# A change to a kernel

A Trainium2 kernel in raw Bass. Each change is traced through the code before it is run; then its result is given, and at the end why.

## The inputs

From the reference program:

~~~python
D_MODEL = 1024
BATCH = 1
SEQ = 256
DEPTH = 2
DEC_BATCH = 1
DEC_SEQ = 32
PAST_LEN = 512
CHUNK = 64
PLE_DIM = 256
MLA_HEADS = 8
NOPE_DIM = 64
ROPE_DIM = 32
V_DIM = 64
Q_LORA = 384
KV_LORA = 256
ROPE_THETA = 10000.0
Q_BLOCK = 128
ATTN_SCALE = (NOPE_DIM + ROPE_DIM) ** -0.5
HG_HEADS = 4
HG_DK = 128
HG_DV = 128
HG_FDIM = HG_HEADS * HG_DK
HG_IDIM = HG_HEADS * HG_DV
HG_BLOCK = 16
N_GROUPS = 4
EXPERTS_PER_GROUP = 8
N_EXPERTS = N_GROUPS * EXPERTS_PER_GROUP
TOP_K = 2
D_EXPERT = 512
MOE_BLOCK = 128
DN_ALPHA = (2 * DEPTH) ** 0.25
DN_BETA = (8 * DEPTH) ** -0.25
EPS = 1e-6
SPLITS = (Q_LORA, KV_LORA, ROPE_DIM, HG_FDIM, HG_FDIM, HG_IDIM, HG_IDIM, D_MODEL, D_MODEL)
D_IN = Q_LORA + KV_LORA + ROPE_DIM + 2 * HG_FDIM + 2 * HG_IDIM + 2 * D_MODEL
kernel_name = 'hybrid_mla_hgrn2_hmoe_stream_step'
~~~

The reference program's inputs, by name, type and shape:

~~~text
x_prompt: float32 [1, 256, 1024]
x_sample: float32 [1, 32, 1024]
p_prompt: float32 [2, 1, 256, 256]
p_sample: float32 [2, 1, 32, 256]
cache_ckv: float32 [2, 1, 512, 256]
cache_krope: float32 [2, 1, 512, 32]
state_hgrn: float32 [2, 1, 4, 128, 128]
ln0_g: float32 [1024]
ln0_b: float32 [1024]
w_in: float32 [2, 1024, 4768]
q_norm: float32 [2, 384]
w_uq: float32 [2, 384, 768]
kv_norm: float32 [2, 256]
w_uk: float32 [2, 256, 8, 64]
w_uv: float32 [2, 256, 8, 64]
hg_lb: float32 [2, 512]
hg_norm: float32 [2, 512]
w_br_a: float32 [2, 512, 1024]
w_br_b: float32 [2, 512, 1024]
w_out: float32 [2, 1024, 1024]
ln1_g: float32 [2, 1024]
ln1_b: float32 [2, 1024]
w_router_group: float32 [2, 1024, 4]
w_router_expert: float32 [2, 1024, 32]
w_e_gate: float32 [2, 32, 1024, 512]
w_e_up: float32 [2, 32, 1024, 512]
w_e_down: float32 [2, 32, 512, 1024]
w_ple: float32 [2, 256, 1024]
w_ple_gate: float32 [2, 1024, 1024]
ln2_g: float32 [2, 1024]
ln2_b: float32 [2, 1024]
~~~

## The kernel

This version passes the check below. Parts that the changes do not touch are left out, as marked.

~~~python
import numpy as np
import concourse.bass as bass
from concourse import mybir
from contextlib import ExitStack
F32 = mybir.dt.float32
I32 = mybir.dt.int32
U32 = mybir.dt.uint32
ALU = mybir.AluOpType
ACT = mybir.ActivationFunctionType
AX = mybir.AxisListType
D = 1024
SEQ, DEC, PAST = 256, 32, 512
DEPTH = 2
CHUNK = 64
HEADS, NOPE, ROPE, VDIM = 8, 64, 32, 64
QK = NOPE + ROPE
QL, KVL = 384, 256
# ... lines 18 to 21 left out
ALPHA = (2 * DEPTH) ** 0.25
# ... lines 23 to 25 left out
P = 128
NT = [128, 128, 32]
T0 = [0, 128, 256]
T = 288
# ... lines 30 to 35 stand in the diff
C_END = C_ROPE + 3 * 64
def constants():
# ... lines 38 to 56 left out
    for i in range(3):
        pos = (np.arange(P) + (T0[i] if i < 2 else PAST)).astype(np.float32)
# ... lines 59 to 62 left out
def mask_rows():
    r = np.zeros((2, 2, SEQ), np.float32)
    for i in range(2):
        r[0, i, 2 * i * CHUNK:(2 * i + 1) * CHUNK] = 1.0
# ... lines 67 to 78 stand in the diff
    out += [("pl",)]
    out += [("pg", j, h) for j in range(2) for h in range(2)]
    return out
PIECES = weight_pieces()
MOE_PIECES = [(w, h, e) for w in ("eg", "eu", "ed") for h in range(2) for e in range(QUAD)]
LAYER_PIECES = len(PIECES) + QUADS * len(MOE_PIECES)
OFF = dict(cq=(0, 384), kv=(384, 672), f=(672, 1184), q=(1184, 1696), i=(1696, 2208), g=(2208, 2720),
# ... lines 86 to 105 stand in the diff
        for h in range(HH):
            if h < HH - 1:
                j += [("E", t, h + 1, b) for b in range(SUM_BANKS[t])]
            j += [("A", t, h, b) for b in range(SUM_BANKS[t])]
# ... lines 110 to 120 stand in the diff
    j += [("pT", t) for t in range(3)]
# ... lines 122 to 140 left out
        for layer in range(DEPTH):
# ... lines 142 to 153 left out
    def number(self, key, g=0):
        return self.at[key][0] + 1 + (g * len(MOE_JOBS) if key[1] == "moe" else 0)
    def bank(self, key):
        return self.at[key][1]
    def uses(self, key, g=0):
        return self.at[key][2] + (g * self.moe_uses[self.at[key][1]] if key[1] == "moe" else 0)
class Steps:
    def __init__(self, eng, sem):
        self.eng, self.sem, self.n, self.per, self.g = eng, sem, 0, 0, None
    def step(self, ins):
        self.n += 1
        ins.then_inc(self.sem, 1)
        self.eng.wait_ge(self.sem, self.n if self.g is None else self.n + self.g * self.per)
    def enter(self, per):
        self.per, self.first = per, self.n
    def leave(self, turns):
        assert self.n - self.first == self.per, (self.n - self.first, self.per)
        self.n, self.g = self.first + turns * self.per, None
def last_use(key):
    name = key[0]
    if name in ("cq", "kv", "f", "q", "i", "g"):
# ... lines 175 to 177 left out
    if name in ("uk", "uv"):
# ... lines 179 to 185 stand in the diff
          ln0_g, ln0_b, w_in, q_norm, w_uq, kv_norm, w_uk, w_uv, hg_lb, hg_norm,
# ... lines 187 to 191 left out
    with ctx:
        def sb(name, cols, dt=F32):
            return ctx.enter_context(nc.sbuf_tensor(name, [P, cols], dt))
        def sem(name):
            return ctx.enter_context(nc.semaphore(name))
        ring = sb("ring", RING * SLOT)
        cst = sb("cst", C_END)
        x = sb("x_sb", 3 * D)[:, :].rearrange("p (t d) -> p t d", t=3)
        xT = sb("xT", 8 * T)[:, :].rearrange("p (c t) -> p c t", c=8)
        lnw = sb("lnw", 2 * D)[:, :].rearrange("p (k d) -> p k d", k=2)
# ... lines 202 to 208 left out
        def carve(start, *shape):
            n = int(np.prod(shape))
            assert start + n <= 22112
            a = arena[:, start:start + n]
            if len(shape) == 2:
                return a.rearrange("p (a b) -> p a b", a=shape[0])
            if len(shape) == 3:
                return a.rearrange("p (a b c) -> p a b c", a=shape[0], b=shape[1])
            return a
        cq = carve(0, 3, QL)
# ... lines 219 to 224 left out
        Y = 4320
# ... lines 226 to 228 left out
        ckvT = carve(Y + 3072, 2, T)
# ... lines 230 to 236 left out
        cT = carve(Y, 2, KEYS)
# ... lines 238 to 241 left out
        AT = Z + 1952
        aT = carve(AT, 4, T)
        H = AT + 1152
        lf = carve(H, 3, 512)
        hk = carve(H + 1536, 3, 512)
        hq = carve(H + 3072, 3, 512)
        hv = carve(H + 4608, 3, 512)
        hg = carve(H + 6144, 3, 512)
# ... lines 250 to 257 left out
        oT = carve(10240, 4, T)
# ... lines 259 to 266 stand in the diff
        pT = carve(3840, 2, T)
# ... lines 268 to 283 left out
        extra_w = [carve(13312 + i * SLOT, SLOT) for i in range(QUAD)]
        cst_c = cst[:, :]
# ... lines 286 to 291 stand in the diff
        suf = cst[:, C_SUF:C_SUF + P]
# ... lines 293 to 306 left out
        oss = sm[:, 96:108]
# ... lines 308 to 314 stand in the diff
        consts_in = sem("consts_in")
# ... lines 316 to 318 left out
        lnw_in = sem("lnw_in")
# ... lines 320 to 345 left out
        att_out = sem("att_out")
# ... lines 347 to 353 stand in the diff
        route_v = sem("route_v")
# ... lines 355 to 370 left out
        def job_done(eng, key, g=0):
            eng.wait_ge(matmuls_done, book.number(key, g))
        def job_read(eng, key, g=0):
            eng.wait_ge(bank_emptied[book.bank(key)], book.uses(key, g) + 1)
# ... lines 375 to 377 left out
        def emptied(ins, key):
            return ins.then_inc(bank_emptied[book.bank(key)], 1)
        def bank(key):
            return banks[book.bank(key)]
        def further_passes(eng, layer, turn, body, each_pass=None):
            eng.wait_ge(counts_out, layer + 1)
            fullest = eng.value_load(counts[0:1, 0:1], min_val=0, max_val=T)
            with eng.If(fullest > CAP):
                with eng.Fori(1, MAX_PASS) as k:
                    if each_pass:
                        each_pass()
                    with eng.Fori(0, QUADS) as g:
                        tokens = eng.value_load(counts[0:1, bass.ds(g + 1, 1)], min_val=0, max_val=T)
                        with eng.If(tokens > k * CAP):
                            body(g, eng.snap(turn))
                            eng.reg_add(turn, turn, 1)
# ... lines 394 to 399 left out
            return b[:, 0:4 * step].rearrange("p (c t) -> p c t", c=4)[:, :, 0:NT[t]]
# ... lines 401 to 407 stand in the diff
            shape[axis] = n
            return a.broadcast_to(shape)
        @block.sync
        def _(sp):
            def wait_used(n, g=0):
                layer, k = divmod(n, LAYER_PIECES)
                if k < len(PIECES):
                    job_done(sp, (layer,) + last_use(PIECES[k]))
                    return
                quad, i = divmod(k - len(PIECES), len(MOE_PIECES))
                w, h, _ = MOE_PIECES[i]
                if h == 0:
                    order = ("eg", "eu", "ed").index(w) + 1
                    sp.wait_ge(halves_used, 3 * (QUADS * layer + quad) + order + g * 3)
# ... lines 422 to 431 stand in the diff
            sp.dma_start(lnw[:, 0, :], ln0_g.partition_broadcast(P)).then_inc(ln0_in, 16)
            sp.dma_start(lnw[:, 1, :], ln0_b.partition_broadcast(P)).then_inc(ln0_in, 16)
            sp.dma_start(ident, consts[:, C_ID:C_ID + P]).then_inc(ident_in, 16)
            for layer in range(DEPTH):
                win = w_in[layer].rearrange("(p c) n -> p c n", c=8)
                for key in PIECES:
                    n = piece_number(layer, key)
                    name = key[0]
                    if n == RING // 2:
                        sp.dma_start(cst_c[:, C_ID + P:C_END], consts[:, C_ID + P:C_END]).then_inc(consts_in, 16)
                    if name in ("cq", "kv", "f", "q", "i", "g"):
                        a, b = OFF[name]
                        load(n, 4, b - a, win[:, 4 * key[1]:4 * key[1] + 4, a:b])
                    elif name in ("ga", "gb"):
# ... lines 446 to 467 left out
                with sp.Fori(0, QUADS - 1) as g:
                    for i, (w, h, e) in enumerate(MOE_PIECES):
                        src = experts[w][bass.ds(g * QUAD + (QUAD + e), 1), :, h, :].rearrange("e p n -> p e n")
                        load(first + len(MOE_PIECES) + i, 1, SLOT, src, g)
        @block.gpsimd
        def _(pool):
# ... lines 474 to 476 left out
            def load_ln(k, g_row, b_row):
                pool.wait_ge(ln_out, 3 * k)
                pool.dma_start(lnw[:, 0, :], g_row.partition_broadcast(P)).then_inc(lnw_in, 16)
                pool.dma_start(lnw[:, 1, :], b_row.partition_broadcast(P)).then_inc(lnw_in, 16)
            for layer in range(DEPTH):
# ... lines 482 to 495 left out
                for t in range(3):
                    job_read(pool, (layer, "kv", t))
                    dst = ckv_p[layer, 0, T0[t]:T0[t] + P, :] if t < 2 else ckv_s[layer, 0]
                    pool.dma_start(dst, ckv[0:NT[t], t, :]).then_inc(stored, 16)
                    pool.wait_ge(kr_out, 3 * layer + t + 1)
                    dst = krope_p[layer, 0, T0[t]:T0[t] + P, :] if t < 2 else krope_s[layer, 0]
                    pool.dma_start(dst, krp[0:NT[t], t, NOPE:QK]).then_inc(stored, 16)
# ... lines 503 to 506 left out
                job_read(pool, (layer, "aTs"))
                pool.memset(state[0][:, :, :], 0.0).then_inc(zeroed, 1)
                pool.dma_start(state[1][:, :, :], state_hgrn[layer, 0].rearrange("h k v -> k h v")).then_inc(state_in, 16)
                for i in range(2):
                    job_read(pool, (layer, "Sn", 1 + i))
                    dst = (state_p if i == 0 else state_s)[layer, 0].rearrange("h k v -> k h v")
                    pool.dma_start(dst, state[i][:, :, :]).then_inc(stored, 16)
                job_read(pool, (layer, "oT", 2))
# ... lines 515 to 521 stand in the diff
            pool.wait_ge(ln_out, 3 * (1 + 2 * DEPTH))
            for t in range(3):
                dst = y_prompt[0, T0[t]:T0[t] + P, :] if t < 2 else y_sample[0]
                pool.dma_start(dst, x[0:NT[t], t, :]).then_inc(stored, 16)
            pool.wait_ge(stored, 16 * (8 * DEPTH + 3))
        @block.tensor
        def _(pe):
            def open_bank(key, g=0):
                if book.at[key][2]:
# ... lines 531 to 538 stand in the diff
                return pe.matmul(out, lhsT, rhs, start=first, stop=last, skip_group_check=True)
            def project(layer, key, tiles, lhs, width, names, blocks=4):
                ns = [piece_number(layer, nm) for nm in names]
                for n in ns:
                    arrived(n)
                for t in tiles:
                    b = open_bank((layer,) + key + (t,))
                    k = 0
                    for n in ns:
                        w = slot(n)[:, 0:blocks * width].rearrange("p (c n) -> p c n", c=blocks)
                        for c in range(blocks):
                            first, last = k == 0, k == blocks * len(ns) - 1
                            tokens = lhs[:, k, T0[t]:T0[t] + NT[t]]
                            if t == 2 and width == 512:
                                for cols, out in cuts(b, t):
                                    ins = mm(out, tokens, w[:, c, cols], first, last)
                            else:
                                ins = mm(b[0:NT[t], 0:width], tokens, w[:, c, :], first, last)
                            k += 1
                    done(ins)
            def transposes(layer, key, parts, wait=None):
                b = open_bank((layer,) + key)
                for a, m, src in parts:
                    ins = pe.transpose(b[0:m, a:a + src.shape[0]], src, ident[0:src.shape[0], 0:src.shape[0]])
                done(ins)
            turn = pe.alloc_register("pe_turn")
            pe.reg_mov(turn, 0)
# ... lines 566 to 568 left out
            for layer in range(DEPTH):
# ... lines 570 to 573 left out
                for t in range(3):
                    for h in range(2):
# ... lines 576 to 582 stand in the diff
                    job_read(pe, (layer, "cq", t))
                    pe.wait_ge(kr_out, 3 * layer + t + 1)
                    n = NT[t]
                    transposes(layer, ("cT", t), [(c * P, P, cq[0:n, t, c:QL:3]) for c in range(3)]
                               + [(3 * P, QK, krp[0:n, t, :])])
# ... lines 588 to 594 stand in the diff
                    n = piece_number(layer, ("uq", h))
                    arrived(n)
                    w = slot(n)[:, 0:1152].rearrange("p (c n) -> p c n", c=3)
                    for t in range(3):
                        b = open_bank((layer, "uq", t, h))
                        for c in range(3):
                            ins = mm(b[0:NT[t], 0:384], cqT[:, c, T0[t]:T0[t] + NT[t]], w[:, c, :], c == 0, c == 2)
# ... lines 602 to 630 left out
                for i in range(2):
                    nkeys = P * (i + 1)
                    per = 512 // nkeys
                    for h in range(2):
                        job_read(pe, (layer, "qT", i, h))
                    for n in range(HEADS // per):
                        b = open_bank((layer, "S", i, n))
                        for k in range(per):
                            h = n * per + k
# ... lines 640 to 646 stand in the diff
                            transposes(layer, ("PT", i, kt, h),
# ... lines 648 to 662 left out
                for k in range(4):
                    transposes(layer, ("cc", k), [(c * P, P, cache[:, k, c:KVL:2]) for c in range(2)] + [(256, QK, krc[:, k, :])])
                combined("i", (2,))
# ... lines 666 to 671 stand in the diff
                b = open_bank((layer, "ql"))
# ... lines 673 to 676 left out
                for k in range(4):
                    job_read(pe, (layer, "cc", k))
                job_read(pe, (layer, "ql"))
                qs = qTs[0:QK, :, :].rearrange("p h q -> p (h q)")
                for r in range(2):
                    b = open_bank((layer, "ss", r))
                    for c in range(2):
                        mm(b[:, 0:PAST], qlatT[:, c, r * P:(r + 1) * P], cT[:, c, 0:PAST], c == 0, False)
                    done(mm(b[:, 0:PAST], qs[:, r * P:(r + 1) * P], kcT[0:QK, 0:PAST], False, True))
                b = open_bank((layer, "ss", 2))
                for r in range(2):
                    for c in range(2):
# ... lines 689 to 695 stand in the diff
                    parts = []
                    for kt in tiles:
# ... lines 698 to 704 stand in the diff
                for c in range(2):
# ... lines 706 to 709 left out
                combined("g", (2,))
                job_read(pe, (layer, "lat"))
                b = open_bank((layer, "aTs"))
# ... lines 713 to 728 left out
                def begin_tile(t):
# ... lines 730 to 732 left out
                    pe.wait_ge(lf_out, 3 * layer + t + 1)
# ... lines 734 to 741 stand in the diff
                    lo = FIRST_LEVEL[t]
# ... lines 743 to 771 left out
                    for h in range(HH):
                        c = slice(h * DK, (h + 1) * DK)
                        mm(b[0:n, c], att[0:n, h, 0:n], hv[0:n, t, c], True, False)
# ... lines 775 to 778 left out
                    for h in range(HH):
                        c = slice(h * DK, (h + 1) * DK)
                        ins = mm(b[:, c], hk[0:n, t, c], hv[0:n, t, c], True, True)
# ... lines 782 to 790 stand in the diff
                    job_read(pe, (layer, "oT", t))
# ... lines 792 to 798 stand in the diff
                    pe.wait_ge(mg_out, 6 * layer + 4 + t)
                    for h in range(2):
                        if t < 2:
                            parts = [((c % 4) * P, P, mg[:, t, c * P:(c + 1) * P]) for c in range(4 * h, 4 * h + 4)]
                        else:
                            parts = [(0, P, mg[:, t, h * P:(h + 1) * P])]
                        transposes(layer, ("mT", t, h), parts)
# ... lines 806 to 808 left out
                for t in range(3):
                    for h in range(2):
                        job_read(pe, (layer, "mT", t, h))
# ... lines 812 to 869 left out
                pe.wait_ge(sel_out, (QUADS + 1) * layer + 1)
# ... lines 871 to 875 left out
                with pe.Fori(0, QUADS) as g:
# ... lines 877 to 892 left out
                    pe.wait_ge(sel_out, (QUADS + 1) * layer + 2 + g)
# ... lines 894 to 965 left out
        def _(act):
# ... lines 967 to 976 left out
            def read_x(key_name, layer, dst):
                for t in range(3):
# ... lines 979 to 981 left out
                    src = transposed(bank(key), t, key_name == "mT")
                    emptied(act.copy(dst[:, 0:4, T0[t]:T0[t] + n], src), key)
            turn = act.alloc_register("act_turn")
# ... lines 985 to 987 left out
            for layer in range(DEPTH):
# ... lines 989 to 1008 left out
                if layer == 1:
                    act.wait_ge(lb_v, 1)
                    step(act.activation(one_mlb, ln_lb, ACT.Sigmoid, scale=-1.0))
# ... lines 1012 to 1014 left out
                    for t in range(3):
                        act.wait_ge(f_gap, t + 1)
                        w = fw[0:NT[t], t, :]
# ... lines 1018 to 1036 stand in the diff
                        job_done(act, key)
                        emptied(act.copy(q[0:NT[t], t, 384 * h:384 * h + 384], bank(key)[0:NT[t], 0:384]), key)
                for t in range(2):
                    key = (layer, "V", t)
                    job_done(act, key)
                    emptied(act.copy(val[:, t, :], bank(key)[:, :]), key)
                for t in range(2):
                    key = (layer, "qT", t, 0)
                    job_done(act, key)
                    src = bank(key)[0:QK, :].rearrange("p (h t) -> p h t", h=4)
                    emptied(act.copy(qT[0:QK, 0:4, T0[t]:T0[t] + P], src), key)
                key = (layer, "qTs")
                job_done(act, key)
                emptied(act.copy(qTs[0:QK, :, :], bank(key)[0:QK, 0:256].rearrange("p (h t) -> p h t", h=HEADS)), key)
                for i in range(2):
                    nkeys = P * (i + 1)
                    per = 512 // nkeys
                    for n in range(HEADS // per):
                        key = (layer, "S", i, n)
                        act.wait_ge(nmax, 8 * layer + 2 * i + n + 1)
                        for k in range(per):
                            h = n * per + k
# ... lines 1059 to 1065 stand in the diff
                        emptied(act.copy(probT[:, kt, 0:4, :], bank(key)[:, :].rearrange("p (h t) -> p h t", h=4)), key)
                    key = (layer, "aT", i)
                    job_done(act, key)
                    emptied(act.copy(aT[:, :, T0[i]:T0[i] + P], bank(key)[:, :].rearrange("p (c t) -> p c t", c=4)), key)
                for k in range(4):
                    key = (layer, "cc", k)
                    job_done(act, key)
                    b = bank(key)
# ... lines 1074 to 1079 stand in the diff
                new = bank((layer, "ss", 2))
                for r in range(2):
                    key = (layer, "ss", r)
# ... lines 1083 to 1086 left out
                                         bias=nb[:, r:r + 1], scale=SCALE, accum_out=psum_[:, 2 * r + 1:2 * r + 2])
                    if r == 0:
# ... lines 1089 to 1095 stand in the diff
                    if i == 0:
                        ins = act.copy(probT_s[:, 0:2, :], bank(key)[:, :].rearrange("p (k t) -> p k t", k=2))
# ... lines 1098 to 1108 stand in the diff
                def decays(t, h):
# ... lines 1110 to 1118 left out
                def begin_tile(t):
# ... lines 1120 to 1122 left out
                    emptied(act.copy(hqT[:, :, 0:n], bank(key)[:, :].rearrange("p (h t) -> p h t", h=HH)[:, :, 0:n]), key)
                    decays(t, 0)
                begin_tile(0)
                for t in range(3):
                    n = NT[t]
                    key = (layer, "suf", t)
                    job_done(act, key)
# ... lines 1130 to 1135 stand in the diff
                        c = slice(h * DK, (h + 1) * DK)
# ... lines 1137 to 1139 left out
                    o4 = oss[0:n, 4 * t:4 * t + 4]
# ... lines 1141 to 1164 stand in the diff
                    job_done(act, key)
                    src = bank(key)[:, 0:256].rearrange("p (c t) -> p c t", c=2)[:, :, 0:NT[t]]
                    emptied(act.copy(pT[:, :, T0[t]:T0[t] + NT[t]], src), key)
                layer_norm(1 + 2 * layer, (0, 1))
                for j in range(2):
                    for t in range(3):
                        w = held(t)
                        key = (layer, "pl", j, t)
                        job_done(act, key)
                        emptied(act.copy(pgate[:, t, w * j:w * j + w], bank(key)[:, 0:w]), key)
                    if j == 0:
                        layer_norm(1 + 2 * layer, (2,))
                read_x("t1", layer, xT)
# ... lines 1178 to 1210 left out
                def more(g, n):
                    for r in range(6):
                        act.wait_ge(more_matmuls, n * 9 + 1 + (0, 2, 3, 4, 5, 7)[r])
                        for e in range(QUAD):
                            src = experts[r // 2][bass.ds(g * QUAD + e, 1), :, r % 2, :].rearrange("e p n -> p (e n)")
                            act.dma_start(extra_w[e], src).then_inc(more_weights, 16)
                        if r == 2:
                            act.activation(eh[:, :], banks[3][:, :], ACT.Silu).then_inc(more_gated, 1)
# ... lines 1219 to 1227 left out
        def _(dve):
            steps = Steps(dve, vec_step)
            step = steps.step
            def layer_norm(k, t, src):
# ... lines 1232 to 1241 left out
                dve.tensor_tensor(xt, xt, lnw[0:n, 1, :], ALU.add).then_inc(ln_out, 1)
            def read_x(key_name, layer, dst):
                for t in range(3):
# ... lines 1245 to 1247 left out
                    src = transposed(bank(key), t, key_name == "mT")
# ... lines 1249 to 1257 left out
            turn = dve.alloc_register("dve_turn")
# ... lines 1259 to 1264 left out
            for layer in range(DEPTH):
# ... lines 1266 to 1290 left out
                for t in range(3):
# ... lines 1292 to 1302 left out
                    else:
                        dve.tensor_tensor(kt, kt, one_mlb[0:n, :], ALU.mult).then_inc(hk_out, 1)
# ... lines 1305 to 1340 left out
                for i in range(2):
                    nkeys = P * (i + 1)
                    per = 512 // nkeys
                    for n in range(HEADS // per):
# ... lines 1345 to 1348 left out
                        dve.tensor_scalar(nb[:, hs], mx[:, hs], -SCALE, None, ALU.mult).then_inc(nmax, 1)
                    for n in range(HEADS // per):
# ... lines 1351 to 1354 left out
                        dve.tensor_tensor(pr, pr, bcast(prec[:, hs], 2, nkeys), ALU.mult).then_inc(prob_out, 1)
# ... lines 1356 to 1365 left out
                for r in range(2):
# ... lines 1367 to 1370 left out
                    dve.tensor_scalar(nb[:, r:r + 1], mx[:, 2 * r:2 * r + 1], -SCALE, None, ALU.mult).then_inc(nmax, 1)
                for r in range(2):
# ... lines 1373 to 1380 left out
                    dve.tensor_scalar(pr, pr, prec[:, r:r + 1], None, ALU.mult).then_inc(prob_s_out, 1)
# ... lines 1382 to 1384 left out
                def products(t, h):
# ... lines 1386 to 1395 left out
                    dve.tensor_tensor(qo, d[:, 0:nl, :], bcast(hqT[:, h, 0:n], 1, nl), ALU.mult).then_inc(qh_out, 1)
                    dve.tensor_tensor(ko, d[:, 0:nl, :], bcast(hkT[:, h, 0:n], 1, nl), ALU.mult).then_inc(kh_out, 1)
# ... lines 1398 to 1406 left out
                for t in range(3):
# ... lines 1408 to 1412 left out
                    dve.tensor_tensor(hk[0:n, t, :], hk[0:n, t, :], osb[0:n, :], ALU.mult).then_inc(ksuf_out, 1)
                    for h in range(HH):
# ... lines 1415 to 1418 left out
                        for k in range(nbk):
# ... lines 1420 to 1424 left out
                            src = bank(key)[0:n, 0:nn * n].rearrange("p (l t) -> p l t", l=nn)
                            emptied(dve.tensor_tensor(a[0:n, ls, :], src, m, ALU.mult), key)
# ... lines 1427 to 1433 left out
                    for h in range(HH):
                        c = slice(h * DK, (h + 1) * DK)
                        ins = dve.scalar_tensor_tensor(osb[0:n, c], bank(key)[0:n, c], oss[0:n, 4 * t + h:4 * t + h + 1],
# ... lines 1437 to 1443 stand in the diff
                    if t == 0:
# ... lines 1445 to 1448 left out
                    for h in range(HH):
                        c = slice(h * DK, (h + 1) * DK)
                        ins = dve.scalar_tensor_tensor(st[:, h, :], st[:, h, :], bend[:, 4 * t + h:4 * t + h + 1],
                                                       bank(key)[:, c], ALU.mult, ALU.add)
                    emptied(ins, key)
                    job_read(dve, key)
# ... lines 1455 to 1476 stand in the diff
                        dve.tensor_tensor(part, part, other, ALU.add).then_inc(mg_out, 1)
                read_x("mT", layer, mT)
                for j in range(2):
                    for t in range(3):
                        key = (layer, "wo", j, t)
                        job_done(dve, key)
                        for cols, src in cuts(bank(key), t):
                            xt = x[0:NT[t], t, 512 * j + cols.start:512 * j + cols.stop]
                            ins = dve.scalar_tensor_tensor(xt, xt, ALPHA, src, ALU.mult, ALU.add)
# ... lines 1486 to 1490 left out
                for t in range(3):
# ... lines 1492 to 1513 left out
                    dve.tensor_scalar(r[:, 42:43], r[:, 24:25], -1.0, None, ALU.mult).then_inc(route_e, 1)
# ... lines 1515 to 1596 left out
                def more(g, n):
# ... lines 1598 to 1605 left out
                    dve.tensor_tensor(hid[:, :], eh[:, :], banks[4][:, :], ALU.mult).then_inc(more_read, 1)
# ... lines 1607 to 1645 left out
~~~

## The check

Each version is built for the chip and then run in the instruction-level simulator with its race detector on. The run must end, and the outputs must be finite and agree with the reference within bounds. A version can fail by a data race, a semaphore race, a deadlock, NaN or inf, wrong values, a read of memory that it has not written, or a refusal by the build. The simulator fills memory that was never written with NaN and refuses most reads of bytes that still belong to an earlier tile.

## Change 1, to the kernel above

~~~diff
--- before.py
+++ after.py
@@ -30,6 +30,7 @@
 KEYS = PAST + DEC
 LEVELS = 7
 RING, SLOT = 8, 2048
+EXTRA = 4
 QUAD, QUADS, CAP = 4, EXPERTS // 4, 32
 MAX_PASS = -(-T // CAP)
 C_ID, C_LEV, C_SUF, C_MASK, C_TRI, C_ONE, C_IOTA, C_ROPE = np.cumsum([0, 128, 1024, 128, 1024, 128, 128, 32]).tolist()
@@ -67,12 +68,13 @@
         r[1, i, (2 * i + 1) * CHUNK:(2 * i + 2) * CHUNK] = -BIG
     return r
 SUM_BANKS = [2, 2, 1]
+EARLY_GATES = [[("ga", 0, 1)], [("gb", 0, 0)], [("gb", 0, 2), ("gb", 0, 1)]]
 FIRST_LEVEL = [0, 0, 2]
 def weight_pieces():
     out = []
-    out += [(name, h) for name in ("cq", "kv", "f", "q") for h in range(2)]
+    out += [(name, h) for name in ("cq", "kv", "f", "q", "i") for h in range(2)]
     out += [("uq", 0), ("uq", 1), ("uk", 0), ("uv", 0)]
-    out += [(name, h) for name in ("i", "g") for h in range(2)]
+    out += [("g", 0), ("g", 1)]
     for j in range(2):
         out += [("ga", j, 0), ("ga", j, 1), ("gb", j, 0), ("gb", j, 1), ("bra", j), ("brb", j)]
     out += [("wo", j, h) for j in range(2) for h in range(2)]
@@ -86,20 +88,19 @@
            ga=(2720, 3744), gb=(3744, 4768))
 def tensor_jobs():
     j = [("tx", t, h) for t in range(3) for h in range(2)]
-    for name in ("cq", "kv", "f"):
+    for name in ("cq", "kv", "f", "q"):
         j += [(name, t) for t in range(3)]
-    j += [("cT", t) for t in range(3)] + [("kvT", t) for t in range(3)]
-    j += [("q", t) for t in range(3)]
+    j += [("cT", t) for t in range(3)] + [("kvT", t) for t in range(3)] + [("i", 0)]
     j += [("uq", t, h) for h in range(2) for t in range(3)]
     j += [("kT", i) for i in range(4)] + [("V", t) for t in range(2)]
     j += [("qT", t, h) for t in range(2) for h in range(2)] + [("qTs",)]
     for i in range(2):
-        j += [("S", i, n) for n in range(2 + 2 * i)] + [("i", i)]
+        j += [("S", i, n) for n in range(2 + 2 * i)] + [("i", 1) if i == 0 else ("g", 0)]
         j += [("PT", i, kt, h) for kt in range(i + 1) for h in range(2)]
         j += [("aT", i)]
-    j += [("cc", k) for k in range(4)] + [("i", 2)] + [("wuT", i) for i in range(4)] + [("ql",)]
-    j += [("ss", 0), ("ss", 1), ("ss", 2), ("g", 0)] + [("PTs", i) for i in range(3)]
-    j += [("g", 1), ("lat",), ("g", 2), ("aTs",)]
+    j += [("cc", k) for k in range(4)] + [("i", 2)] + [("wuT", i) for i in range(4)] + [("g", 1), ("ql",)]
+    j += [("ss", 0), ("ss", 1), ("ss", 2), ("ga", 0, 0)] + [("PTs", i) for i in range(3)]
+    j += [("ga", 0, 2), ("lat",), ("g", 2), ("aTs",)]
     j += [("hq", 0), ("hk", 0), ("E", 0, 0, 0), ("E", 0, 0, 1)]
     for t in range(3):
         j += [("suf", t)]
@@ -110,11 +111,7 @@
         j += [("o", t), ("Sn", t)]
         if t < 2:
             j += [("hq", t + 1), ("hk", t + 1)] + [("E", t + 1, 0, b) for b in range(SUM_BANKS[t + 1])]
-        j += [("ga", 0, t)]
-        if t == 2:
-            j += [("gb", 0, 0)]
-        j += [("oT", t)]
-    j += [("gb", 0, 1), ("gb", 0, 2)]
+        j += EARLY_GATES[t] + [("oT", t)]
     j += [(w, 0, t) for w in ("bra", "brb") for t in range(3)]
     j += [(w, 1, t) for w in ("ga", "gb", "bra", "brb") for t in range(3)]
     j += [("mT", t, h) for t in range(3) for h in range(2)]
@@ -179,7 +176,25 @@
         return ("aTs",)
     if name == "pl":
         return ("pl", 1, 2)
+    if name in ("ga", "gb") and key[1] == 0:
+        return (name, 0, 1)
     return (name, key[1], 2)
+def place_pieces():
+    slots, fills, before = [], [], []
+    count, last = [0] * (RING + EXTRA), [None] * (RING + EXTRA)
+    for layer in range(DEPTH):
+        start = len(PIECES) * layer
+        order = [(start + k) % RING for k in range(len(PIECES))]
+        turn = list(range(RING, RING + EXTRA)) + [(start + len(PIECES) + k) % RING for k in range(RING)]
+        order += turn * (QUADS * len(MOE_PIECES) // len(turn))
+        for i in order:
+            slots.append(i)
+            fills.append(count[i])
+            before.append(last[i])
+            count[i] += 1
+            last[i] = len(slots) - 1
+    return slots, fills, before
+SLOT_OF, FILLS, BEFORE = place_pieces()
 def piece_number(layer, key):
     return layer * LAYER_PIECES + PIECES.index(key)
 def build(nc, x_prompt, x_sample, p_prompt, p_sample, cache_ckv, cache_krope, state_hgrn,
@@ -259,8 +274,11 @@
         state = [carve(11392, HH, DK), carve(11904, HH, DK)]
         att = carve(12416, HH, 128)
         mg = carve(H, 3, D)
-        gate_a = [lnw.rearrange("p k d -> p (k d)")[:, 0:1536].rearrange("p (t n) -> p t n", t=3), carve(H + 3072, 3, 512)]
-        gate_b = carve(H + 4608, 3, 512)
+        early = lnw.rearrange("p k d -> p (k d)")
+        gate_a = [[early[:, 0:512], early[:, 512:1024], early[:, 1024:1536]]]
+        gate_a += [[carve(H + 3072 + 512 * t, 512) for t in range(3)]]
+        gate_b = [[early[:, 1536:2048], None, early[:, 1536 - P:1536]]]
+        gate_b += [[carve(H + 4608 + 512 * t, 512) for t in range(3)]]
         mT = xT
         acc = carve(0, 3, D)
         pin = carve(3072, 3, PLE)
@@ -286,6 +304,7 @@
         counts = sb("counts", 16, I32)
         rtmp = sb('rtmp', HEADS * 64)[:, :].rearrange('p (h c) -> p h c', h=HEADS)
         lbtmp = rtmp[:, :, :].rearrange('p h c -> p (h c)')
+        gate_b[0][1] = lbtmp
         ident = cst[:, C_ID:C_ID + P]
         levs = cst[:, C_LEV:C_LEV + 1024].rearrange("p (l t) -> p l t", l=8)
         maskc = cst[:, C_MASK:C_MASK + 1024].rearrange("p (l t) -> p l t", l=8)
@@ -308,7 +327,7 @@
         mvs = sm[:, 108:114]
         bend = sm[:, 116:128]
         banks = [ctx.enter_context(nc.psum_tensor(f"bank{b}", [P, 512], F32)) for b in range(BANKS)]
-        ring_full = [sem(f"ring_full{i}") for i in range(RING)]
+        ring_full = [sem(f"ring_full{i}") for i in range(RING + EXTRA)]
         halves_used = sem("halves_used")
         matmuls_done = sem("matmuls_done")
         bank_emptied = [sem(f"bank_emptied{b}") for b in range(BANKS)]
@@ -347,7 +366,8 @@
         ksuf_out = sem("ksuf_out")
         o_sq = sem("o_sq")
         o_out = sem("o_out")
-        first_gate = sem("first_gate")
+        early_gates = sem("early_gates")
+        out_gates = sem("out_gates")
         mg_out = sem("mg_out")
         x_mix = sem("x_mix")
         route_e = sem("route_e")
@@ -401,7 +421,8 @@
         def held(t):
             return 512 if t < 2 else P
         def slot(n):
-            return ring[:, (n % RING) * SLOT:(n % RING + 1) * SLOT]
+            i = SLOT_OF[n]
+            return ring[:, i * SLOT:(i + 1) * SLOT] if i < RING else extra_w[i - RING]
         def bcast(ap, axis, n):
             a = ap.unsqueeze(axis)
             shape = list(a.shape)
@@ -422,10 +443,12 @@
                 else:
                     job_done(sp, (layer, "moe") + dict(eg=("G",), eu=("U",), ed=("Y", 1))[w], g + quad)
             def load(n, c, cols, src, g=0):
-                if n >= RING:
-                    wait_used(n - RING, g)
+                if SLOT_OF[n] >= RING and n % LAYER_PIECES < len(PIECES) + EXTRA:
+                    job_done(sp, (n // LAYER_PIECES, "mT", 2, 1))
+                elif BEFORE[n] is not None:
+                    wait_used(BEFORE[n], g)
                 dst = slot(n)[:, 0:c * cols].rearrange("p (c n) -> p c n", c=c)
-                sp.dma_start(dst, src).then_inc(ring_full[n % RING], 16)
+                sp.dma_start(dst, src).then_inc(ring_full[SLOT_OF[n]], 16)
             for t in range(3):
                 src = x_prompt[0, T0[t]:T0[t] + P, :] if t < 2 else x_sample[0]
                 sp.dma_start(x[0:NT[t], t, :], src).then_inc(x_in, 16)
@@ -515,7 +538,7 @@
                 for t in range(3):
                     src = p_prompt[layer, 0, T0[t]:T0[t] + P, :] if t < 2 else p_sample[layer, 0]
                     pool.dma_start(pin[0:NT[t], t, :], src).then_inc(ple_in, 16)
-                job_read(pool, (layer, "bra", 0, 2))
+                job_read(pool, (layer, "brb", 0, 2))
                 load_ln(1 + 2 * layer, ln1_g[layer], ln1_b[layer])
                 load_ln(2 + 2 * layer, ln2_g[layer], ln2_b[layer])
                 pool.wait_ge(stored, 16 * 8 * (layer + 1))
@@ -531,8 +554,8 @@
                     pe.wait_ge(bank_emptied[book.bank(key)], book.uses(key, g))
                 return bank(key)
             def arrived(n, g=0):
-                per = len(MOE_PIECES) // RING
-                pe.wait_ge(ring_full[n % RING], 16 * (n // RING + 1) + g * (16 * per))
+                per = len(MOE_PIECES) // (RING + EXTRA)
+                pe.wait_ge(ring_full[SLOT_OF[n]], 16 * (FILLS[n] + 1) + g * (16 * per))
             def done(ins, n=1):
                 return ins.then_inc(matmuls_done, n)
             def mm(out, lhsT, rhs, first, last):
@@ -576,7 +599,9 @@
                         job_read(pe, (layer, "tx", t, h))
                 def combined(name, tiles=range(3)):
                     project(layer, (name,), tiles, xT, OFF[name][1] - OFF[name][0], [(name, 0), (name, 1)])
-                for name in ("cq", "kv", "f"):
+                def gate(name, j, tiles):
+                    project(layer, (name, j), tiles, xT, 512, [(name, j, 0), (name, j, 1)])
+                for name in ("cq", "kv", "f", "q"):
                     combined(name)
                 pe.wait_ge(consts_in, 16)
                 for t in range(3):
@@ -588,7 +613,7 @@
                 for t in range(3):
                     job_read(pe, (layer, "kv", t))
                     transposes(layer, ("kvT", t), [(c * P, P, ckv[0:NT[t], t, c:KVL:2]) for c in range(2)])
-                combined("q")
+                combined("i", (0,))
                 for t in range(3):
                     job_read(pe, (layer, "cT", t))
                 for h in range(2):
@@ -640,7 +665,7 @@
                             ins = mm(b[:, k * nkeys:(k + 1) * nkeys], qT[0:QK + 2, h, T0[i]:T0[i] + P],
                                      kT[0:QK + 2, h, 0:nkeys], True, True)
                         done(ins)
-                    combined("i", (i,))
+                    combined(*(("i", (1,)) if i == 0 else ("g", (0,))))
                     pe.wait_ge(prob_out, 6 * layer + (2 if i == 0 else 6))
                     for kt in range(i + 1):
                         for h in range(2):
@@ -666,6 +691,7 @@
                 for i in range(4):
                     transposes(layer, ("wuT", i), [((2 * (h % 2) + c) * P, NOPE, wk[:, c, h * NOPE:(h + 1) * NOPE])
                                                    for h in (2 * i, 2 * i + 1) for c in range(2)])
+                combined("g", (1,))
                 for i in range(4):
                     job_read(pe, (layer, "wuT", i))
                 job_read(pe, (layer, "qTs"))
@@ -689,7 +715,7 @@
                         mm(b[:, r * DEC:(r + 1) * DEC], qlatT[:, c, r * P:(r + 1) * P], ckvT[:, c, T0[2]:T], c == 0, False)
                     ins = mm(b[:, r * DEC:(r + 1) * DEC], qs[:, r * P:(r + 1) * P], kcT[0:QK, PAST:KEYS], False, True)
                 done(ins)
-                combined("g", (0,))
+                gate("ga", 0, (0,))
                 pe.wait_ge(prob_s_out, 2 * (layer + 1))
                 for i in range(3):
                     tiles = (2 * i, 2 * i + 1) if i < 2 else (4,)
@@ -698,7 +724,7 @@
                         n = min(P, KEYS - kt * P)
                         parts += [((kt % 2) * 256 + r * P, n, prob_s[:, r, kt * P:kt * P + n]) for r in range(2)]
                     transposes(layer, ("PTs", i), parts)
-                combined("g", (1,))
+                gate("ga", 0, (2,))
                 for i in range(3):
                     job_read(pe, (layer, "PTs", i))
                 b = open_bank((layer, "lat"))
@@ -734,8 +760,6 @@
                     transposes(layer, ("hq", t), [(h * P, DK, hq[0:n, t, h * DK:(h + 1) * DK]) for h in range(HH)])
                     transposes(layer, ("hk", t), [(h * P, DK, hk[0:n, t, h * DK:(h + 1) * DK]) for h in range(HH)])
                     sums(t, 0)
-                def gate(name, j, tiles):
-                    project(layer, (name, j), tiles, xT, 512, [(name, j, 0), (name, j, 1)])
                 begin_tile(0)
                 for t in range(3):
                     n = NT[t]
@@ -782,9 +806,8 @@
                     done(ins)
                     if t < 2:
                         begin_tile(t + 1)
-                    gate("ga", 0, (t,))
-                    if t == 2:
-                        gate("gb", 0, (0,))
+                    for name, j, k in EARLY_GATES[t]:
+                        gate(name, j, (k,))
                     pe.wait_ge(o_out, 3 * layer + t + 1)
                     transposes(layer, ("oT", t), [(h * P, P, osb[0:n, h * DK:(h + 1) * DK]) for h in range(HH)])
                 for t in range(3):
@@ -792,7 +815,7 @@
                 for j in range(2):
                     if j == 1:
                         gate("ga", 1, range(3))
-                    gate("gb", j, range(3) if j else (1, 2))
+                        gate("gb", 1, range(3))
                     project(layer, ("bra", j), range(3), aT, 512, [("bra", j)])
                     project(layer, ("brb", j), range(3), oT, 512, [("brb", j)])
                 for t in range(3):
@@ -1018,19 +1041,24 @@
                         step(act.activation(w, w, ACT.Abs))
                         step(act.activation(w, w, ACT.Exp, scale=-1.0))
                         act.activation(w, w, ACT.Ln, bias=1.0).then_inc(f_add, 1)
-                for t in range(3):
-                    key = (layer, "kvT", t)
-                    job_done(act, key)
-                    src = bank(key)[:, 0:256].rearrange("p (c t) -> p c t", c=2)[:, :, 0:NT[t]]
-                    emptied(act.copy(ckvT[:, :, T0[t]:T0[t] + NT[t]], src), key)
                 def projected(name, dst, t, func):
                     key = (layer, name, t)
                     job_done(act, key)
                     for cols, z in cuts(bank(key), t):
                         ins = act.activation(dst[0:NT[t], t, cols], z, func)
                     emptied(ins, key)
+                def early_gate(name, t):
+                    key, w = (layer, name, 0, t), held(t)
+                    job_done(act, key)
+                    emptied(act.copy(dict(ga=gate_a, gb=gate_b)[name][0][t][:, 0:w], bank(key)[:, 0:w]), key)
                 for t in range(3):
                     projected("q", hq, t, ACT.Silu)
+                for t in range(3):
+                    key = (layer, "kvT", t)
+                    job_done(act, key)
+                    src = bank(key)[:, 0:256].rearrange("p (c t) -> p c t", c=2)[:, :, 0:NT[t]]
+                    emptied(act.copy(ckvT[:, :, T0[t]:T0[t] + NT[t]], src), key)
+                projected("i", hv, 0, ACT.Copy)
                 for h in range(2):
                     for t in range(3):
                         key = (layer, "uq", t, h)
@@ -1059,7 +1087,7 @@
                             ins = act.activation(prob[:, h, 0:nkeys], bank(key)[:, k * nkeys:(k + 1) * nkeys], ACT.Exp,
                                                  bias=nb[:, h:h + 1], scale=SCALE, accum_out=psum_[:, h:h + 1])
                         emptied(ins, key)
-                    projected("i", hv, i, ACT.Copy)
+                    projected(*(("i", hv, 1) if i == 0 else ("g", hg, 0)), ACT.Copy)
                     for kt in range(i + 1):
                         key = (layer, "PT", i, kt, 0)
                         job_done(act, key)
@@ -1074,6 +1102,7 @@
                     act.copy(cT[:, :, k * P:(k + 1) * P], b[:, 0:256].rearrange("p (c t) -> p c t", c=2))
                     emptied(act.copy(kcT[0:QK, k * P:(k + 1) * P], b[0:QK, 256:384]), key)
                 projected("i", hv, 2, ACT.Copy)
+                projected("g", hg, 1, ACT.Copy)
                 key = (layer, "ql")
                 job_done(act, key)
                 emptied(act.copy(qlatT[:, :, :], bank(key)[:, :].rearrange("p (c t) -> p c t", c=2)), key)
@@ -1089,7 +1118,7 @@
                         ins.then_inc(smax_s, 1)
                     else:
                         emptied(ins, (layer, "ss", 2))
-                projected("g", hg, 0, ACT.Silu)
+                early_gate("ga", 0)
                 for i in (0, 2):
                     key = (layer, "PTs", i)
                     job_done(act, key)
@@ -1098,11 +1127,11 @@
                     else:
                         ins = act.copy(probT_s[0:DEC, 4, :], bank(key)[0:DEC, 0:256])
                     emptied(ins, key)
-                projected("g", hg, 1, ACT.Silu)
+                early_gate("ga", 2)
                 key = (layer, "lat")
                 job_done(act, key)
                 emptied(act.copy(latT[:, :, :], bank(key)[:, :].rearrange("p (c t) -> p c t", c=2)), key)
-                projected("g", hg, 2, ACT.Silu)
+                projected("g", hg, 2, ACT.Copy)
                 key = (layer, "aTs")
                 job_done(act, key)
                 emptied(act.copy(aT[:, :, T0[2]:T], bank(key)[:, 0:128].rearrange("p (c t) -> p c t", c=4)), key)
@@ -1130,6 +1159,11 @@
                     emptied(act.activation(osb[0:n, :], bank(key)[0:n, :], ACT.Exp), key)
                     for h in range(1, HH):
                         decays(t, h)
+                    if t == 0:
+                        for k in range(3):
+                            z = hg[0:NT[k], k, :]
+                            job_read(act, (layer, "g", k))
+                            act.activation(z, z, ACT.Silu).then_inc(out_gates, 1)
                     key = (layer, "o", t)
                     job_done(act, key)
                     for h in range(HH):
@@ -1141,24 +1175,22 @@
                     rstd(o4, o4, 1.0 / DK, n, o_sq)
                     if t < 2:
                         begin_tile(t + 1)
-                    key = (layer, "ga", 0, t)
-                    job_done(act, key)
-                    emptied(act.copy(gate_a[0][:, t, 0:held(t)], bank(key)[:, 0:held(t)]), key)
+                    for name, _, k in EARLY_GATES[t]:
+                        early_gate(name, k)
                     key = (layer, "oT", t)
                     job_done(act, key)
                     emptied(act.copy(oT[:, :, T0[t]:T0[t] + n], bank(key)[:, :].rearrange("p (h t) -> p h t", h=HH)[:, :, 0:n]), key)
-                for t in range(3):
-                    z = gate_a[0][:, t, 0:held(t)]
-                    job_read(act, (layer, "ga", 0, t))
-                    act.activation(z, z, ACT.Sigmoid).then_inc(first_gate, 1)
-                for j, name, dst in ((0, "gb", gate_b), (1, "ga", gate_a[1]), (1, "gb", gate_b)):
+                for name, dst in (("ga", gate_a), ("gb", gate_b)):
+                    for t in range(3):
+                        z = dst[0][t][:, 0:held(t)]
+                        job_read(act, (layer, name, 0, t))
+                        act.activation(z, z, ACT.Sigmoid).then_inc(early_gates, 1)
+                for name, dst in (("ga", gate_a), ("gb", gate_b)):
                     for t in range(3):
                         w = held(t)
-                        key = (layer, name, j, t)
-                        if j == 1 and name == "gb":
-                            act.wait_ge(mg_out, 6 * layer + t + 1)
+                        key = (layer, name, 1, t)
                         job_done(act, key)
-                        emptied(act.activation(dst[:, t, 0:w], bank(key)[:, 0:w], ACT.Sigmoid), key)
+                        emptied(act.activation(dst[1][t][:, 0:w], bank(key)[:, 0:w], ACT.Sigmoid), key)
                 read_x("mT", layer, mT)
                 for t in range(3):
                     key = (layer, "pT", t)
@@ -1437,7 +1469,7 @@
                                                        hn_row[0:n, c], ALU.mult, ALU.mult)
                     emptied(ins, key)
                     job_read(dve, key)
-                    job_read(dve, (layer, "g", t))
+                    dve.wait_ge(out_gates, 3 * layer + t + 1)
                     dve.tensor_tensor(osb[0:n, :], osb[0:n, :], hg[0:n, t, :], ALU.mult).then_inc(o_out, 1)
                     key = (layer, "Sn", t)
                     job_done(dve, key)
@@ -1455,22 +1487,24 @@
                     if t < 2:
                         job_read(dve, (layer, "hq", t + 1))
                         products(t + 1, 0)
+                def gate_ready(name, j, t):
+                    if j == 0:
+                        dve.wait_ge(early_gates, 6 * layer + ("ga", "gb").index(name) * 3 + t + 1)
+                    else:
+                        job_read(dve, (layer, name, j, t))
                 for j in range(2):
                     for t in range(3):
                         w = held(t)
                         part = mg[:, t, w * j:w * j + w]
                         key = (layer, "bra", j, t)
-                        if j == 0:
-                            dve.wait_ge(first_gate, 3 * layer + t + 1)
-                        else:
-                            job_read(dve, (layer, "ga", j, t))
+                        gate_ready("ga", j, t)
                         job_done(dve, key)
-                        emptied(dve.tensor_tensor(part, gate_a[j][:, t, 0:w], bank(key)[:, 0:w], ALU.mult), key)
+                        emptied(dve.tensor_tensor(part, gate_a[j][t][:, 0:w], bank(key)[:, 0:w], ALU.mult), key)
                     for t in range(3):
                         w = held(t)
-                        part, other = mg[:, t, w * j:w * j + w], gate_b[:, t, 0:w]
+                        part, other = mg[:, t, w * j:w * j + w], gate_b[j][t][:, 0:w]
                         key = (layer, "brb", j, t)
-                        job_read(dve, (layer, "gb", j, t))
+                        gate_ready("gb", j, t)
                         job_done(dve, key)
                         emptied(dve.tensor_tensor(other, other, bank(key)[:, 0:w], ALU.mult), key)
                         job_read(dve, key)
~~~

### Trace

1. Hunks in order.
- EXTRA = 4 is added. EARLY_GATES is added. The pieces of "i" move before "uq".
- `tensor_jobs`: "q" comes earlier, "i" 0, "i" 1 and the "g" jobs shift, and the ga/gb jobs of half 0 spread out. Banks follow the new numbering.
- `last_use` names tile 1 for ga/gb with j = 0. `place_pieces` gives SLOT_OF, FILLS and BEFORE over 12 slots.
- gate_a[0] and gate_b[0] move into lnw, and gate_b[0][1] into lbtmp. The half-1 gates stay in the H area.
- ring_full grows to 12. `first_gate` becomes `early_gates` and `out_gates`.
- `slot`, `load` and `arrived` use the new tables; slots 8 to 11 are extra_w (arena 13312 to 21504).
- Pool waits for ("brb", 0, 2) instead of ("bra", 0, 2) before `load_ln`.
- PE order follows the jobs. ACT: q before kvT, hg copied raw, Silu at t == 0, Sigmoid batched.
- DVE: `out_gates` and `gate_ready`.

2. Slot numbers. PIECES has 10 + 4 + 2 + 12 + 4 + 1 + 4 = 37 entries and MOE_PIECES 24, so a layer has 37 + 192 = 229. In layer 0 the pieces take slots k % 8, ending at slot 4 (k = 36). `turn` is 8, 9, 10, 11, 5, 6, 7, 0 to 4, repeated 192 // 12 = 16 times. Layer 1 starts at 37 % 8 = 5, the oldest ring slot. The list gets 229 entries per layer, matching `piece_number`.

3. Do the loop waits agree? A quad is 24 pieces, two turns, so piece i has one slot in every quad. `per` = 24 // 12 = 2, and `16 * (FILLS[n] + 1) + g * 32` grows by two fills per quad. On SP, quad 1 piece i has BEFORE = n - 12: for i = 0 that is quad 0 piece 12 ("eu", h = 1), waiting for job U of g + 0; for i = 12 it is quad 1 piece 0 ("eg", h = 0), waiting on `halves_used` with g * 3 added. Each turn moves quad and g alike, and g = 6 reaches quad 7. The counts hold.

4. First fill of extra_w. For pieces 37 to 40 of a layer the test `n % LAYER_PIECES < len(PIECES) + EXTRA` selects `job_done(sp, (layer, "mT", 2, 1))`. That job is the last mT transpose, so PE has read mg by then, and DVE's gate reads precede the `mg_out` that PE waited for. The later buffers at lines 268 to 283, pgate among them, are left out, so their place against 13312 to 21504 is not judged. In the further passes ACT's DMA waits on `more_matmuls`.

5. Ring order against use, the deadlock question. ga 0 0 is piece 16, in slot 0 after piece 8 ("i", 0); PE runs ("i", 2) before ("ss", 0) and ga after ("ss", 2). gb 1 0 is piece 24, after piece 16, whose last use is now ("ga", 0, 1) at HGRN t = 0; the PE order of tiles is 0, 2, 1, so tile 1 is last. For gb the order is 0, then 2, then 1, again 1 last. bra 1 (26) follows gb 0 0, freed at t = 2. No load waits for a job behind the one it feeds.

6. Job order against PE and ACT. PE runs q, cT, kvT, i 0, uq, as listed; ACT drains q, kvT, i 0, uq. After cc: i 2, wuT, g 1, ql on PE, and i 2, g 1, ql on ACT. After ss 2: ga 0, PTs, ga 2, lat, g 2, aTs on both. `gate` is now defined beside `combined`, before its first call. The sequences match, so no bank cycle appears.

7. `out_gates`: ACT issues three Silus in place at t == 0, each after `job_read(act, (layer, "g", k))`, so the copy has landed. DVE waits for 3 * layer + t + 1, which is 1, 2, 3, then 4, 5, 6. ACT does not need DVE's o result before them. `early_gates` counts 6 per layer, ga as 1 to 3 and gb as 4 to 6, as `gate_ready` computes.

8. Early gates inside lnw: do they overlap one another? gate_a[0] takes columns 0:512, 512:1024, and 1024:1152 in use, since held(2) = 128. gate_b[0][2] is 1408:1536 and gate_b[0][0] is 1536:2048. They are disjoint. lbtmp is 512 wide, enough for gate_b[0][1]; its other uses sit on left-out lines. Does ga overwrite layer-norm weights too soon? ga reads xT, which comes from tx of all tiles, which comes after the layer norm that last read lnw. That side is ordered.

9. The other side: when may Pool refill lnw? Pool runs `job_read(pool, (layer, "brb", 0, 2))`, then `load_ln(1 + 2 * layer, ...)`, whose wait `ln_out, 3 * k` is 3 in layer 0, already met because those were the first layer norms. It then DMAs both rows of lnw. `job_read` needs only the increment of `emptied` for brb 0 2. On DVE that is on `emptied(dve.tensor_tensor(other, other, bank(key)[:, 0:w], ALU.mult), key)`, with `other` = gate_b[0][2] = columns 1408:1536, that is lnw[:, 1, 384:512].

10. DVE's next lines are `job_read(dve, key)` and `dve.tensor_tensor(part, part, other, ALU.add).then_inc(mg_out, 1)`. The add reads `other`, lnw bytes, after the very increment that releases Pool. Pool waits for no `mg_out`. Both engines are released by one semaphore value and nothing orders the second. Before the change the half-0 gate in lnw was gate_a alone, read last by the bra multiply that signalled; the gate_b product is read once more after its signal.

11. Could something else order it? Pool's DMA of lnw[:, 1, :] is issued after that of lnw[:, 0, :], with no wait between. The Trainium skill's DMA page says that only a completion semaphore, waited on before issue, gives order, and the architecture overview says that engines run in parallel unless a semaphore stands between them. DMA start-up of about 1 µs makes a wrong value unlikely, but it is not an edge. So the read of columns 1408:1536 by DVE and the write by Pool's DMA are unordered, in both layers.

12. Weighing. Ring placement, job order and gate counters hold on the printed lines; left-out buffers keep some doubt over extra_w and the earlier hg and hv writes. The certain fault is the missing order between the add of brb 0 2 and the refill of lnw, in layer 0. Values would mostly survive, so the race detector should report it first: a data race in SBUF.

Verdict before the run: it fails with a data race (chance of passing: 6 in 100).

### Result

The version failed with a data race.

~~~text
RaceCondition: Single-core race (core 0)
WRITE(lnw) without proper synchronization with prior op READ(lnw) which is DVE instruction #237, but this WRITE is only synchronized with DVE instructions through #236. The current op is SDMA packets on SWDGE queue 0 (qPoolDynamic) engines 0,1,2,3,4,5,6,7,8,9,10,11,12,13,14,15 (#36 on engine 0).
Prior Instruction I-6657 : DVE TensorTensor wait:S[bank_emptied3]>=19 out=[dt.float32@arena_set+16480:[[22112, 128], [1, 128]]] in=[dt.float32@arena_set+16480:[[22112, 128], [1, 128]], dt.float32@lnw_set+1408:[[2048, 128], [1, 128]]] op=AluOpType.add  update:S[mg_out]++1
Current Instruction I-594 :  PL DMACopy out=[dt.float32@lnw_set+1024:[[2048, 128], [1, 1024]]] in=[dt.float32@in_ln1_b_set:[[0, 128], [1, 1024]]] queue=qPoolDynamic mode=Copy oob_is_err=True cce_op=AluOpType.bypass single_packet=False ant_dge_precooked=False  update:S[lnw_in]+=16
~~~

## Trying a fix

Steps 9 and 10 found this: DVE #237, the `mg_out` add, reads `lnw` from column 1408, while `emptied` on #236 already releases the Pool write of `ln1_b`. Pool needs the add's own completion, the third `mg_out` of the layer; the early gates can then stay in `lnw`.

~~~diff
--- before.py
+++ after.py
@@ -539,5 +539,5 @@
                     src = p_prompt[layer, 0, T0[t]:T0[t] + P, :] if t < 2 else p_sample[layer, 0]
                     pool.dma_start(pin[0:NT[t], t, :], src).then_inc(ple_in, 16)
-                job_read(pool, (layer, "brb", 0, 2))
+                pool.wait_ge(mg_out, 6 * layer + 3)
                 load_ln(1 + 2 * layer, ln1_g[layer], ln1_b[layer])
                 load_ln(2 + 2 * layer, ln2_g[layer], ln2_b[layer])
~~~

`mg_out` rises six times a layer, so `6 * layer + 3` is the add of half 0, tile 2, the last reader of gates in `lnw`; the earlier adds and the bra products precede it on DVE. Those adds need nothing from the awaited Pool loads, so no cycle appears. Later `mg_out` increments follow the counted ones. The remaining risk is a hidden fault in the left-out uses of `lbtmp` or in arena buffers under `extra_w`. Chance of passing: 80 in 100.

The patched version passed the check.

The run confirms that waiting for the third `mg_out` of the layer gives the refill the order it lacked; the patched version was not run on a chip. This cures the fault and gives up only the overlap of the add with the refill of `lnw`. The early gates keep their places. The check met no fault in `lbtmp` or `extra_w`, whose other uses are left out in whole or in part. The printed code shows no second place to mend.

## Why change 1 failed

The rule is that a write to bytes which another engine still reads needs an edge, direct or through other waits, from that engine's last read. The Trainium skill's architecture overview calls unsynced concurrent access to the same memory a real hazard.

In the passing kernel `gate_a[0]` was the only gate buffer in `lnw`, and its last read was the bra multiply whose increment Pool awaited. On a chip nothing orders the failing pair either, so harm is possible, though unlikely given the DMA's start-up of about 1 µs.

The trace in hindsight. Steps 8 to 10 decided it and hold: step 8 placed the tile-2 gate at 1408:1536, step 9 found that Pool is released by the multiply, and step 10 named the later add.

One clause of step 1 is false: `gate_a[0]` does not move into lnw, since it lay in the same columns, 0 to 1535, before the change, as step 10 implies; of the two, only gates of `gate_b[0]` move there. The piece counts, 229 per layer, the 12 slots and the `out_gates` and `early_gates` values recount as stated.

Where PE raises `more_matmuls` (step 4) stands on left-out lines, as do the lifetimes of pgate and the other uses of lbtmp in step 8. The patched version keeps all of these with one changed wait and passed the check, which is no proof for the chip.

To carry over. When a change moves an operand into a buffer that another queue refills, find the last read of those bytes and check that the refill waits for that instruction's increment or for one ordered after it. The increment of an earlier instruction, such as the in-place write before that read, is not enough.
